# A change to a kernel

A Trainium2 kernel in raw Bass. Each change is traced through the code before it is run; then its result is given, and at the end why.

## The inputs

From the reference program:

~~~python
D_MODEL = 2048
BATCH = 1
SEQ = 256
DEPTH = 1
DEC_BATCH = 8
DEC_SEQ = 4
PAST_LEN = 1024
PAGE_SIZE = 128
HEAD_DIM = 64
MIX_A = D_MODEL // 2
H_A = MIX_A // HEAD_DIM
DIL_GROUPS = ((128, 1), (512, 4), (2048, 16))
WIN_MAX = 2048
N_BUCKETS = 32
MAX_DISTANCE = 2048
MIX_B = D_MODEL - MIX_A
H_B = 4
DV_B = MIX_B // H_B
DK_B = DV_B // 2
KEY_B = H_B * DK_B
GATE_RANK = 16
GATE_TAU = 16.0
GLA_CHUNK = 16
D_FF = ((8 * D_MODEL // 3 + 255) // 256) * 256
CONV_W = 3
EPS = 1e-6
ATTN_SCALE = HEAD_DIM ** -0.5
SPLIT_SIZES = (MIX_A, MIX_A, MIX_A, KEY_B, KEY_B, MIX_B, MIX_B, GATE_RANK)
IN_COLS = sum(SPLIT_SIZES)
kernel_name = 'hybrid_dilated_gla_convffn_step'
_drawn_inputs = setup_inputs
def setup_inputs(seed: int = 0) -> dict:
    key = jax.random.key(seed)
    ks = jax.random.split(key, 25)
    nrm = lambda i, shape, scale: scale * jax.random.normal(ks[i], shape, jnp.float32)
    gain = lambda i, shape: 1.0 + nrm(i, shape, 0.05)
    wbuf = min(WIN_MAX, PAST_LEN)
    return {
        'x_prompt': nrm(0, (BATCH, SEQ, D_MODEL), 1.0),
        'x_sample': nrm(1, (DEC_BATCH, DEC_SEQ, D_MODEL), 1.0),
        'cache_k_win': nrm(2, (DEPTH, DEC_BATCH, wbuf, H_A, HEAD_DIM), 1.0),
        'cache_v_win': nrm(3, (DEPTH, DEC_BATCH, wbuf, H_A, HEAD_DIM), 1.0),
        'state_gla': nrm(4, (DEPTH, DEC_BATCH, H_B, DK_B, DV_B), 1.0),
        'state_conv': nrm(5, (DEPTH, DEC_BATCH, CONV_W - 1, D_FF), 1.0),
        'c_prompt': nrm(6, (BATCH, D_MODEL), 1.0),
        'c_sample': nrm(7, (DEC_BATCH, D_MODEL), 1.0),
        'rel_bias': nrm(8, (N_BUCKETS, H_A), 0.5),
        'norm1_g': gain(9, (DEPTH, D_MODEL)),
        'norm2_g': gain(10, (DEPTH, D_MODEL)),
        'w_ada': nrm(11, (DEPTH, D_MODEL, 6 * D_MODEL), 0.5 * D_MODEL ** -0.5),
        'b_ada': nrm(12, (DEPTH, 6 * D_MODEL), 0.02),
        'w_in': nrm(13, (DEPTH, D_MODEL, IN_COLS), D_MODEL ** -0.5),
        'q_norm_g': gain(14, (DEPTH, HEAD_DIM)),
        'k_norm_g': gain(15, (DEPTH, HEAD_DIM)),
        'w_gate2': nrm(16, (DEPTH, GATE_RANK, KEY_B), GATE_RANK ** -0.5),
        'b_gate2': nrm(17, (DEPTH, KEY_B), 0.1),
        'a_out_g': gain(18, (DEPTH, HEAD_DIM)),
        'gla_out_g': gain(19, (DEPTH, DV_B)),
        'w_out': nrm(20, (DEPTH, D_MODEL, D_MODEL), D_MODEL ** -0.5),
        'w_up': nrm(21, (DEPTH, D_MODEL, 2 * D_FF), D_MODEL ** -0.5),
        'conv_w': nrm(22, (DEPTH, CONV_W, D_FF), CONV_W ** -0.5),
        'conv_b': nrm(23, (DEPTH, D_FF), 0.02),
        'w_down': nrm(24, (DEPTH, D_FF, D_MODEL), D_FF ** -0.5),
    }
def setup_inputs(seed=0):
    import zlib
    import numpy as np
    out = dict(_drawn_inputs(seed))
    spreads = {}
    factors = {'q_norm_g': 5.875, 'a_out_g': 5.344, 'gla_out_g': 8.0, 'conv_b': 27.297}
    for name, (base, spread) in spreads.items():
        noise = np.random.default_rng([zlib.crc32(name.encode()), seed]).standard_normal(out[name].shape)
        drawn = base * np.exp(spread * noise) if base else spread * noise
        out[name] = __import__('jax').numpy.asarray(drawn.astype(out[name].dtype))
    for name, factor in factors.items():
        out[name] = (out[name] * factor).astype(out[name].dtype)
    return out
~~~

## The kernel

This version passes the check below. Parts that the changes do not touch are left out, as marked.

~~~python
import math
from contextlib import ExitStack
import concourse.bass as bass
import numpy as np
from concourse import mybir
F32 = mybir.dt.float32
F32R = mybir.dt.float32r
ACT = mybir.ActivationFunctionType
ALU = mybir.AluOpType
AX_X = mybir.AxisListType.X
P = 128
D = 2048
SEQ = 256
NB, TS = 8, 4
NS = NB * TS
TOK = SEQ + NS
ROW = 320
PAST = 1024
H_A, HD = 16, 64
# ... lines 20 to 22 left out
D_FF = 5632
EPS = 1e-6
TAU = 16.0
KD = D // P
KF = D_FF // P
NC9 = 1 + NB
# ... lines 29 to 35 left out
SLOTS, SLOT = 4, 11 * 256
BUFS, CHUNK = 4, 1024
# ... lines 38 to 58 left out
def constants():
    parts = []
    def add(name, a):
        full = np.zeros((P, a.shape[1]), np.float32)
# ... lines 63 to 83 left out
    add("hot_s", np.concatenate(
        [np.concatenate([one_hot(PAST + k - pos), one_hot(k - a % TS)], 1) for k in t], 0))
    old = multiplicity(PAST + t[:, None] - pos[None])[r % TS]
    new = []
    for g in range(NB // 2):
        b = 2 * g + r // 64
        m = multiplicity((r % TS)[:, None] - (a % TS)[None])
# ... lines 91 to 96 stand in the diff
    k, n = D // (P * rows), w.shape[1] // columns
    return np.ascontiguousarray(w.reshape(k, rows, P, n, columns).transpose(3, 0, 2, 1, 4).reshape(n, k, P, rows * columns))
def weight_slabs(w_in, w_out, w_up, w_down, w_ada):
    early = np.arange(2 * D).reshape(2, KD // 4, 2, 256)
    early[:, 0] = early[:, 0].transpose(1, 0, 2).copy()
    first = column_blocks(w_in[0, 0:D, 2048:5120], 4, 512)[:, 0].reshape(6, P, 4, 512)
# ... lines 103 to 113 left out
    last = k[:, :, 4].transpose(0, 3, 6, 5, 1, 4, 2)
# ... lines 115 to 126 left out
        self.sem, self.names, self.at = sem, names, 0
    def step(self, name):
        assert self.names[self.at] == name, (self.names[self.at], name)
        self.at = (self.at + 1) % len(self.names)
        return self.sem, 1
    def upto(self, name, turn=0):
        return self.sem, (turn + 1) * len(self.names) + self.names.index(name) + 1
def build(nc, a, o, bias_rows):
    ctx = ExitStack()
    with ctx:
        def sb(name, shape):
            return ctx.enter_context(nc.sbuf_tensor(name, shape, F32))
        def sem(name):
            return ctx.enter_context(nc.semaphore(name))
# ... lines 141 to 145 left out
        ring = sb("ring", [P, SLOTS, SLOT])
        xT = sb("xT", [P, KD, TOK])
# ... lines 148 to 151 left out
        work = sb("work", [P, 2048])
        keep = CONST_LAYOUT["sum_groups"][0] + NC9
        con = sb("con", [P, keep])
        small = sb("small", [P, 313])
        c32 = sb("c32", [P, KD, 32])
# ... lines 157 to 167 left out
        mrow = sb("mrow", [P, 512])
# ... lines 169 to 175 left out
        weights_hi_lo = sb("weights_hi_lo", [P, 2 * BUFS * CHUNK])
        ps = ctx.enter_context(nc.psum_tensor("ps", [P, 8, 512], F32))
        def cview(name, rows=P):
            at, n = CONST_LAYOUT[name]
            return con[0:rows, at:at + n]
        ident, halves, ones = cview("ident"), cview("halves"), cview("ones")
# ... lines 182 to 190 stand in the diff
            at, n = CONST_LAYOUT[name]
# ... lines 192 to 200 stand in the diff
        btab = work[0:H_A, 0:512]
        rs = work[:, 656:944]
        bias_s = work[:, 1248:2016]
        wglr = kv_rows[:, :, :].rearrange("p a (k c) -> p (a k) c", c=32)
        stat = work[:, 2016:2032]
# ... lines 206 to 214 left out
        bias_p = work[:, 0:1024].rearrange("p (j e c) -> p j e c", j=2, e=2)
# ... lines 216 to 255 left out
        yst = work[:, 0:1152].rearrange("p (n c) -> p n c", n=4)
        HOMES = 22
        full = [sem(f"slot_full{s}") for s in range(SLOTS)]
        unit_in = [sem(f"cache_unit_in{h}") for h in range(HOMES)]
        raw_used = sem("raw_slabs_used")
# ... lines 261 to 267 stand in the diff
        lo_done = sem("chunks_lo")
        used = sem("chunks_used")
        tile_done = sem("first_tiles_summed")
        part_a, part_v = sem("first_partial_sums_kept"), sem("second_partial_sums_kept")
        tile_a, tile_v = sem("first_tiles_kept"), sem("second_tiles_kept")
        act_hi, act_lo = sem("act_hi"), sem("act_lo")
        x_in = [sem(f"x_half_in{n}") for n in range(2)]
        con_in, c_in, vec_in, rel_in, temp_in, gates_in, vrow_in = (
            sem(n) for n in ("con_in", "c_in", "vec_in", "rel_in", "temp_in", "gates_in", "vrow_in"))
        btab_out = sem("bias_table_out")
        biasp_in = [sem(f"bias_pair_in{j}") for j in range(2)]
        pool_turns, row_turns, copy_turns = sem("pool_turns"), sem("row_turns"), sem("copy_turns")
        k_out, v_out = sem("new_keys_out"), sem("v_rows_out")
        stp_out = sem("prompt_state_out")
        conv_out = sem("conv_rows_out")
        y_out = [sem(f"y_tiles_out{h}") for h in range(2)]
# ... lines 284 to 300 stand in the diff
        NG = [st("norm1_groups", "m", "s", "r0", "r1", "r2", "r3"), st("norm2_groups", "m", "s", "t0", "t1", "t2", "t3")]
        NS_ = [st("norm1_scale", "scale"), st("norm2_scale", "scale")]
        NL = [st("norm1_lower", "l0", "l1", "l2", "l3"), st("norm2_lower", "l0", "l1", "l2", "l3")]
        AT = st("ada_tensor", "turn_a", "turn_b")
        AA = st("ada_scalar", "rows_a", "rows_b")
        AV = st("ada_vector", "mod")
        AF = st("first_ada_vector", "mod")
        NF = st("second_half_norm", "scale", "m", "s")
# ... lines 309 to 312 left out
        TO = st("pair_output", "out")
        TQ = st("pair_squares", "squares")
        TV = st("pair_vector", "ms", "q", "k", "samples", "biased", "max",
# ... lines 316 to 319 left out
        SQ = st("sample_queries", "qd")
        SV = st("sample_vector", "biased", "max", "recip", "norm")
        SU = st("sample_rows_back", "out")
# ... lines 323 to 325 left out
        BV = st("late_ada_vector", "mod0", "mod1")
        RT = st("gla_tensor", "z", "vrows", "att_s", *(f"att{i}" for i in range(4)), "kdrows",
                *(f"att{i}" for i in range(4, 8)), "state", "os_rows", "att_turned", "o", "states0", "states1", "sum")
        RV = st("gla_vector", "z", "la", "cum", "rb", "dq", "dd", "zero_att", "qp", "qe", "ke", "kd",
                *(f"ki{i}" for i in range(4)), *(f"ki{i}" for i in range(4, 8)), "kdr", "v_lo", "att", "att_s", "kd_hi", "kd_lo", "kdm",
                "state0", "state_half", "state1")
        RN = st("gla_output", "ms", "o0", "o1")
        RG = st("gla_gated", "o")
# ... lines 334 to 338 left out
        OL = st("gated_lower", *(f"l{k}" for k in range(4)))
        OA = st("onorm_scalar", "sq0", "sq1", "ln0", "rs0", "hi0", "ln1", "rs1", "hi1")
        OV = st("onorm_vector", "ms0", "done0", "ms1", "lo0", "done1", "lo1")
        UV = st("out_vector", *(x for n in range(4) for x in (f"s{n}", f"u{n}")))
        FV = st("up_vector", "hist", "a0", "b0", "conv0", "act0", "a1", "b1", "conv1", "last", "act1")
        FA = st("up_scalar", "g0", "silu0", "g1", "silu1")
        FZ = st("first_fills", "keep", "zero_qd", "zero")
        DV_ = st("down_vector", "s0", "u0", "s1", "u1")
        DE = st("last_odd_vector", "s", "u")
        SL_IN, SL_OUT, SL_UP, SL_DOWN = 32, 128, 160, 248
        CH_IN, CH_OUT, CH_UP, CH_DOWN = 0, 96, 128, 304
        RAW_ADA2, RAW_OUT = 32, 64
        LATE_CHUNKS = (2, 4, 3, 5)
# ... lines 352 to 357 left out
        first_rows = [rows_hi_lo[:, c:c + 2048].rearrange("p (k c) -> p k c", k=4) for c in (640, 2688, 5760, 7808)]
        def slab(s, k, c):
            return ring[:, s, 0:k * c].rearrange("p (k c) -> p k c", k=k)
# ... lines 361 to 375 left out
        UNITS = list(range(24, 40, 2))
# ... lines 377 to 404 left out
        def in_slab(w):
            return 2 * (w % 2), 16 * (w // 2) + 32
# ... lines 407 to 415 left out
            return ps[:, 0:2, :] if e % 2 else ps[:, 2:4, :]
        def out_slab(w):
# ... lines 418 to 429 stand in the diff
            before = LEAD_HOMES[0:a].count(kind) // 2
            if kind == "S":
# ... lines 432 to 477 left out
        @block.sync
        def _(sp):
# ... lines 480 to 489 stand in the diff
            def half_loads(w, columns, chunks, which=range(8)):
                for s in which:
# ... lines 492 to 502 stand in the diff
                    e, c = CHUNKS[2 * w]
                    sp.dma_start(ring[:, slot, 0:2048], a["w_in_early"][(UNITS[e] - 16) // 4, c]).then_inc(full[slot], 16)
                else:
                    half_load(w_in, w % 2, UNITS[w // 2] // 2, slot)
            def out_half(w):
                n, c = out_chunk(2 * w)
                sp.wait_ge(lo_done, CH_OUT + 2 * w - 2)
                half_load(w_out, c // 2, n, out_slab(w)[0])
            def last_load(z):
                src = w_ada[:, z % KD, D * LATE_CHUNKS[2 + z // KD]:D * LATE_CHUNKS[2 + z // KD] + D]
# ... lines 513 to 515 left out
                if spare:
                    sp.dma_start(gate_rows[:, at, :], src).then_inc(gate_in[at], 16)
                else:
                    sp.dma_start(ring[:, at, 0:D], src).then_inc(full[at], 16)
            def lead_load(a):
                sp.wait_ge(raw_used, lead_freed(a))
                ada_load(8 + a)
            def late_load(r):
# ... lines 524 to 552 stand in the diff
            def unit_used(x):
                g, k = x // 20, x % 20
                return SB.upto(f"s{(k - 2) % 10}", g) if k < 10 else SO.upto(f"t{(k - 10) // 2}", g)
            def cache_load(x):
                if x < 8:
                    sp.wait_ge(s0_out, 128)
                    sp.wait_ge(raw_used, RAW_OUT - 1 if x < 3 else RAW_OUT)
# ... lines 560 to 573 left out
                src = a["cache_k_win"][g, k] if k < 10 else a["cache_v_win"][g, k - 10]
# ... lines 575 to 638 left out
            with sp.Fori(0, 4) as i:
                for s in range(8):
                    kg, h = s // 2, s % 2
                    sp.wait_ge(lo_done, i * 24 + (CH_DOWN + 6 * kg + 3 * h - 6))
                    sp.dma_start(ring[:, s % SLOTS, :], w_down[bass.ds(i * 2 + h, 1), kg].rearrange("a p c -> p (a c)")
                                 ).then_inc(full[s % SLOTS], 16)
            sp.wait_ge(*DE.upto("u", 0))
            sp.dma_start(o["y"][:, 15], yst[:, 3]).then_inc(last_odd_out, 16)
            for s, n in ((conv_out, 16), (k_out, 128), (v_out, 256), (stp_out, 64), (s0_out, 128), (y_out[0], 64),
                         (y_out[1], 48), (last_even_out, 16), (last_odd_out, 16)):
# ... lines 649 to 667 stand in the diff
            pool.wait_ge(*PV_.upto("bias_p"))
# ... lines 669 to 687 left out
            with pool.Fori(0, PAIRS // 2) as i:
                for j in range(2):
# ... lines 690 to 701 left out
                    cols = bass.ds(p * P, P)
# ... lines 703 to 714 left out
            for i in range(4):
                for h in range(2 if i < 3 else 1):
                    pool.wait_ge(*DV_.upto(f"u{h}", i))
# ... lines 718 to 720 left out
        def _(pe):
            mm, turn = nc.tensor.matmul, nc.tensor.transpose
# ... lines 723 to 749 stand in the diff
                mm(ps[0:H_A, 6, :], relb[0:NBUCK, :], tview("hot_p", NBUCK), start=True,
                   stop=True).then_inc(*PT_.step("bias_p"))
                pe.wait_ge(*PV_.upto("rel_rows"))
                pe.wait_ge(*AF.upto("mod", 0))
                mm(ps[:, 5, :], rel_rows, tview("hot_s", P)[:, 0:512], start=True, stop=True)
# ... lines 755 to 775 stand in the diff
                              start=(s % 4 == 0), stop=(s % 4 == 3))
                last.then_inc(raw_used, 1)
            def tile_slab(bank, k, rows):
                for g in range(4):
                    last = mm(ps[32 * g:32 * g + 32, bank, :], c32[:, k, :], rows[:, 512 * g:512 * g + 512],
# ... lines 781 to 787 left out
            def early_slab(s):
                i, half = s // 8, s // 4 % 2
                if s == 8:
                    pe.wait_ge(*PV_.upto("bias_s"))
# ... lines 792 to 799 stand in the diff
                    pe.wait_ge(*AV.upto("mod", i - 1))
# ... lines 801 to 821 stand in the diff
            idle_products(6, 4)
            def three(out, w_hi, w_lo, x_hi, x_lo, start, stop):
                mm(out, w_hi, x_hi, start=start, stop=False)
                mm(out, w_hi, x_lo, start=False, stop=False)
                return mm(out, w_lo, x_hi, start=False, stop=stop)
            def late_ada(r):
                G = r // KD
                slot, landed = late_slab(r)
# ... lines 830 to 836 left out
            def last_slab(z):
                spare, at, landed = last_home(z)
# ... lines 839 to 1060 left out
            def out_product(m):
# ... lines 1062 to 1076 left out
                if m % 2 == 0 and e >= 2:
                    pe.wait_ge(*UV.upto(f"u{(e - 2) % 4}", (e - 2) // 4))
                for k in range(4):
                    if m == 0 and k == 2:
                        pe.wait_ge(*OL.upto("l1"))
                    for t in range(2):
                        w = slice(256 * k + P * t, 256 * k + P * t + P)
# ... lines 1084 to 1091 stand in the diff
                elif j < CH_OUT:
                    in_chunk(j)
                if j == 25:
                    gate_rank()
                if j - 1 in ADA_AT[3::4]:
                    half = ADA_AT[3::4].index(j - 1)
# ... lines 1098 to 1200 left out
                if m == 29:
                    late_turn(2)
# ... lines 1203 to 1210 stand in the diff
            def last_slabs(i, u):
# ... lines 1212 to 1254 left out
                                    last.then_inc(last_even_done, 1)
                            last.then_inc(used, 1)
# ... lines 1257 to 1283 stand in the diff
                f(r, r, ACT.Ln).then_inc(*NA[n].step("ln"))
                act.wait_ge(*NA[n].upto("ln"))
                f(r, r, ACT.Exp, scale=-0.5).then_inc(*NA[n].step("rs"))
            def norm_hi(j, tiles=range(4)):
                for k in tiles:
# ... lines 1289 to 1301 left out
            def hi(i, j, slabs, chunks, turn=16, n=CHUNK, loads=None):
                at = up_chunk(i, j)
                s = at // 2
                act.wait_ge(full[s % SLOTS], i * (loads or 2 * turn) + (slabs // SLOTS + s // SLOTS + 1) * 16 - odd_less(s % SLOTS))
                act.wait_ge(used, i * turn + (chunks + j + 1))
                f(whi[:, j % BUFS, 0:n], ring[:, s % SLOTS, n * (at % 2):n * (at % 2) + n],
# ... lines 1308 to 1314 stand in the diff
                    return
                rows = slab(slot, 4, 512) if j < SPLIT else slab(slot, 8, 256)
                f(whi[:, j % BUFS, :].rearrange("p (k c) -> p k c", k=4), in_chunk_of(rows, j),
                  ACT.Copy).then_inc(hi_done, 1)
            def late_rows(G):
                act.wait_ge(raw_used, RAW_ADA2 + KD * G + KD)
# ... lines 1321 to 1323 left out
                f(mrow[:, :], ps[:, (3, 3, 5, 6)[G], :], ACT.Copy).then_inc(*BS.step(f"rows{G % 2}"))
            def spent(i, chunks, j):
                act.wait_ge(used, i * 16 + (chunks + BUFS + j))
            def ada_rows(i, half):
                act.wait_ge(raw_used, 8 * i + 4 * half + 4)
# ... lines 1329 to 1337 stand in the diff
                act.wait_ge(tile_done, 3 * j + r + 1)
                if j >= 2:
                    act.wait_ge(*PV_.upto("bias_s"))
# ... lines 1341 to 1613 left out
            act.wait_ge(*FV.upto("act1", 10))
            for i in range(4):
                down_turn(i, 24 + LEAD if i < 3 else 24)
            act.wait_ge(*DV_.upto("u1", 3))
            act.dma_start(o["y"][:, 14], yst[:, 2]).then_inc(last_even_out, 16)
# ... lines 1619 to 1632 stand in the diff
                dve.wait_ge(rel_in, 64)
                for t in range(TS):
                    b = slice(32 * t, 32 * t + 32)
                    dst = rel_rows[b, :].rearrange("p (n u j r t) -> p n u j r t", n=2, u=2, j=2, r=4)
                    src = relb[b, :].rearrange("p (j u r) -> p u j r", j=2, u=2)
                    for n in range(2):
                        for u in range(2):
                            last = v.tensor_copy(dst[:, n, u, :, :, t], src[:, u])
                last.then_inc(*PV_.step("rel_rows"))
            def biases():
# ... lines 1643 to 1645 left out
                ms = tview("mult_s", P)
                v.tensor_tensor(bias_s[:, 0:512], ps[:, 5, :], ms[:, 0:512], ALU.add)
                v.tensor_tensor(bias_s[:, 512:CK], ps[:, 3, 0:P], ms[:, 512:CK], ALU.add).then_inc(*PV_.step("bias_s0"))
# ... lines 1649 to 1657 left out
            def out_lo(m):
                slot = out_slab(m // 2)[0]
# ... lines 1660 to 1662 left out
            def gated_lo(k):
                rows = slice(8 + 2 * k, 10 + 2 * k)
# ... lines 1665 to 1667 left out
            def late_mod(G):
                t = KD * LATE_CHUNKS[G]
                src = ps[:, 3 if G < 2 else 7, 0:KD * NC9].rearrange("p (n c) -> p n c", n=KD)
                bias = small[:, BA + t:BA + t + KD].rearrange("p (n a) -> p n a", a=1)
                dve.wait_ge(*BT.upto(*late("turn", G)))
                v.tensor_tensor(modT[:, t:t + KD, :], src, bias.to_broadcast([P, KD, NC9]),
                                ALU.add).then_inc(*BV.step(f"mod{G % 2}"))
            def spent(i, chunks, j):
                dve.wait_ge(used, i * 16 + (chunks + BUFS + j))
            def mod(i):
                for t in (4 * i, KD + 4 * i):
                    src = ps[:, 5 + t // KD, 0:4 * NC9].rearrange("p (n c) -> p n c", n=4)
# ... lines 1680 to 1705 stand in the diff
                scale = modT[:, scl + k0:scl + k0 + m, :]
                v.scalar_tensor_tensor(out=scale, in0=scale, scalar=1.0, in1=gain, op0=ALU.add,
# ... lines 1708 to 1714 stand in the diff
                return hraw[:, k0:k0 + n, SEQ:TOK].rearrange("p k (b t) -> p k b t", t=TS)
            def by_batch(t, n):
                return modT[:, t:t + n, 1:NC9].rearrange("p k (b a) -> p k b a", a=1).to_broadcast([P, n, NB, TS])
            def norm2_scaled(n):
                if n == 0:
                    dve.wait_ge(*NS_[1].upto("scale"))
# ... lines 1721 to 1801 left out
            def in_lo(j):
                slot = in_slab(j // 2)[0]
                if j < HALVED:
                    dve.wait_ge(hi_done, CH_IN + j + 1)
                    v.tensor_tensor(wlo[:, j % BUFS, :], ring[:, slot, CHUNK * (j % 2):CHUNK * (j % 2) + CHUNK],
                                    whi[:, j % BUFS, :].bitcast(F32), ALU.subtract).then_inc(lo_done, 1)
                    return
                rows = slab(slot, 4, 512) if j < SPLIT else slab(slot, 8, 256)
                dve.wait_ge(hi_done, CH_IN + j + 1)
# ... lines 1811 to 1837 stand in the diff
                else:
                    dve.wait_ge(used, CH_IN + BUFS + j + 1)
# ... lines 1840 to 1847 left out
            in_lo(2)
# ... lines 1849 to 1864 stand in the diff
            in_lo(7)
            def early_copy(j):
                dve.wait_ge(used, CH_IN + BUFS + j + 1)
                n, c = CHUNKS[j]
                for t in range(2):
                    tile, bank = UNITS[n] + t, early_banks(j)[t]
# ... lines 1871 to 1977 left out
                    v.tensor_scalar(rso, ps[:, 4, 0:TOK], 1 / DV, EPS, ALU.mult, ALU.add).then_inc(*RN.step("ms"))
# ... lines 1979 to 1996 left out
                    v.tensor_tensor(sqqk, qk, qk, ALU.mult).then_inc(*TQ.step("squares"))
                if r == 1:
                    dve.wait_ge(*TS_.upto("sums", p))
                    v.tensor_scalar(rsqk, ps[:, 4:6, 0:TOK], 1 / HD, EPS, ALU.mult, ALU.add).then_inc(*TV.step("ms"))
# ... lines 2001 to 2118 left out
                v.tensor_scalar(sc, sc, stat[:, 2:3], None, ALU.mult).then_inc(*SV.step("norm"))
# ... lines 2120 to 2210 left out
                    norm2_add((j - 22) // 2)
            norm2_add(6)
# ... lines 2213 to 2219 stand in the diff
                norm2_samples(j)
                if j:
# ... lines 2222 to 2340 left out
_OUTS = [("y", (P, KD, TOK)), ("new_k", (PAIRS, P, TOK)), ("new_v_p", (SEQ, 1024)),
         ("new_gla_p", (H_B, DK, DV)), ("new_conv", (P, KF, 2 + 2 * NB)), ("new_v_s", (NS, 1024)),
         ("new_gla_s", (NB, H_B, DK, DV))]
def kernel(**inputs):
    import concourse.bacc as bacc
    from concourse.bass_utils import run_bass_kernel_spmd
# ... lines 2347 to 2352 stand in the diff
    for name, x in {**inputs, **laid}.items():
        x = np.ascontiguousarray(x)
# ... lines 2355 to 2370 left out
~~~

## The check

Each version is built for the chip and then run in the instruction-level simulator with its race detector on. The run must end, and the outputs must be finite and agree with the reference within bounds. A version can fail by a data race, a semaphore race, a deadlock, NaN or inf, wrong values, a read of memory that it has not written, or a refusal by the build. The simulator fills memory that was never written with NaN and refuses most reads of bytes that still belong to an earlier tile. The race detector takes semaphore waits and drains, with what follows from them, as order. Queue order serves between TensorE's matmuls and transposes, except in the row-tile case below; on another engine it does not order a compute instruction's write after an earlier compute instruction's read, whatever the distance. It also counts as data races, when nothing orders them, two engines on one PSUM bank and 32-partition quadrant, reads included; two matmuls from different row tiles of one tiling mode into one bank and quadrant; and two Pool instructions in which different Q7 cores both read or both write the same 16 partitions, the cores being counted from each operand's start partition. A wait on an engine's compute instruction covers its earlier compute instructions. Most reads of SBUF or PSUM bytes last written under another tensor's name are refused, padding included.

## Change 1, to the kernel above

~~~diff
--- before.py
+++ after.py
@@ -91,6 +91,15 @@
         new.append(np.where(b[:, None] == a[None] // TS, m, NEG))
     add("mult_s", np.concatenate([old] + new, 1).astype(np.float32))
     return np.concatenate(parts, 1)
+def token_tiles(prompt, sample):
+    rows = np.concatenate([prompt.reshape(-1, D), sample.reshape(-1, D)], 0)
+    return np.ascontiguousarray(rows.reshape(-1, KD, P).transpose(2, 1, 0))
+def vector_columns(v):
+    rows = [v[n].reshape(-1, P) for n in ("norm1_g", "norm2_g", "b_ada")]
+    rows += [v["conv_w"][0, n].reshape(-1, P) for n in range(3)] + [v["conv_b"].reshape(-1, P)]
+    rows += [np.tile(v[n].reshape(1, HD), (1, P // HD)) for n in ("q_norm_g", "k_norm_g", "a_out_g")]
+    rows += [v[n].reshape(-1, P) for n in ("gla_out_g", "b_gate2")]
+    return np.ascontiguousarray(np.concatenate(rows, 0).T)
 def channel_tiles(x):
     return np.ascontiguousarray(x.reshape(-1, KF, P).transpose(2, 1, 0))
 def column_blocks(w, rows, columns):
@@ -182,9 +191,8 @@
         causal, causal_s, own_batch = cview("causal"), cview("causal_s", NS), cview("own_batch")
         sum_groups = cview("sum_groups")
         projf = proj[:, :, :].rearrange("p n c -> p (n c)")
-        xr = projf[:, 0:3 * D].rearrange("p (t d) -> p t d", t=3)
-        crow = projf[0:NC9, 6144:6144 + D]
-        vrow = projf[:, 8192:8704].rearrange("p (t d) -> p t d", t=4)
+        open_rows = [projf[:, c:c + 2048].rearrange("p (k c) -> p k c", k=4) for c in (4608, 6656)]
+        cond = projf[:, 8704:8704 + KD * NC9].rearrange("p (k c) -> p k c", k=KD)
         c0, cn = CONST_LAYOUT["hot_p"][0], CONST_LAYOUT["mult_s"]
         temp = projf[:, 4608:4608 + cn[0] + cn[1] - c0]
         def tview(name, rows):
@@ -192,9 +200,8 @@
             return temp[0:rows, at - c0:at - c0 + n]
         relb = projf[:, 11300:11316]
         rel_rows = projf[:, 11328:11456]
-        x_squares = projf[:, 11520:12544]
-        diag = projf[:, 12544:12928].rearrange("p (t c) -> p t c", t=3)
-        x_sums, roots = projf[:, 12928:12934], projf[:, 12936:12939]
+        sq1 = [projf[:, t:t + 2 * TOK].rearrange("p (n c) -> p n c", n=2) for t in (8864, 9440, 10016, 10592, 11520, 12096)]
+        sq1[4:4] = [work[:, t:t + 2 * TOK].rearrange("p (n c) -> p n c", n=2) for t in (0, 944)]
         sq2 = [work[:, t:t + 2 * TOK].rearrange("p (n c) -> p n c", n=2) for t in (0, 944)]
         lead_rows = [ring[:, :, 2048:2560], projf[:, 40 * TOK:40 * TOK + 2048].rearrange("p (k c) -> p k c", k=4)]
         hraw = projf[:, 0:KD * TOK].rearrange("p (n c) -> p n c", n=KD)
@@ -261,7 +268,9 @@
         gate_in = [sem(f"gate_slab_in{s}") for s in range(4)]
         lead_in = [sem(f"lead_slab_in{s}") for s in range(2)]
         first_in = [sem(f"first_slab_in{s}") for s in range(4)]
-        fill_c = sem("condition_zeroed")
+        fill_c, fill_warm = sem("condition_zeroed"), sem("warm_rows_filled")
+        open_in = [sem(f"opening_slab_in{s}") for s in range(2)]
+        half_in = [sem(f"first_half_slab_in{w}") for w in range(2)]
         last_even_done = sem("last_even_tile_summed")
         last_even_out, last_odd_out = sem("last_even_tile_out"), sem("last_odd_tile_out")
         hi_done = sem("chunks_hi")
@@ -284,17 +293,14 @@
         s0_in, s0_out = sem("state_in"), sem("state_out")
         hist_in = sem("history_in")
         st = lambda name, *names: Steps(sem(name), *names)
-        PT_ = st("prep_tensor", *(f"x{k}" for k in range(6)), "c", "x6", "x7", "vectors",
-                 *(f"x{k}" for k in range(8, KD)), "bias_p", "bias_s")
-        PV_ = st("prep_vector", *(f"x{k}" for k in range(6)), "c", "x6", "x7", "vectors",
-                 *(f"x{k}" for k in range(8, KD)), "zero_rel", "rel_rows", "bias_p",
-                 "bias_s0", "bias_s")
+        PT_ = st("prep_tensor", "bias_p", "bias_s")
+        PV_ = st("prep_vector", "zero_rel", "rel_rows", "bias_p", "bias_s0", "bias_s")
         PA_ = st("prep_scalar", "silu_c")
-        NT = [st("norm1_tensor", "roots"), st("norm2_tensor", "s6", "s7")]
-        NA = [st("norm1_scalar", *(f"q{n}" for n in range(6)), "ln", "rs"),
+        NT = [st("norm1_tensor", "s6", "s7"), st("norm2_tensor", "s6", "s7")]
+        NA = [st("norm1_scalar", *(f"q{n}" for n in range(8)), "ln", "rs"),
               st("norm2_scalar", *(f"q{n}" for n in range(8)), "ln", "rs")]
-        NM = [st("norm1_mean", "zero", "sum", "ms", "diag", "rs"), st("norm2_mean", "ms")]
-        NQ = st("norm2_added", *(f"a{n}" for n in range(1, 7)))
+        NM = [st("norm1_mean", "ms"), st("norm2_mean", "ms")]
+        NQ = [st(f"norm{n}_added", *(f"a{n}" for n in range(1, 7))) for n in (1, 2)]
         NX = st("norm2_scaled", *(f"x{n}" for n in range(8)))
         NP = st("norm1_rooted", *(f"t{j}" for j in range(4)))
         NH = [st("norm1_upper", "h0", "h1", "h2", "h3"), st("norm2_upper", "hs", "h0", "h1", "h2", "h3")]
@@ -418,12 +424,14 @@
             t = SL_OUT + 2 * w
             return t % SLOTS, t // SLOTS * 16 + 16 - EVEN_LESS
         ADA_AT = [4 + s // 2 for s in range(8)] + [s // 2 * 2 + 1 for s in range(8, 22)] + [22, 22]
-        LATE_AT = [23 + r // 2 * 4 for r in range(32)]
+        LATE_AT = [24 + r // 2 * 4 for r in range(32)]
         def late_slab(r):
             return 1 + 2 * (r % 2), 16 * (r // 2) + 16 * 7
         def ada_home(s):
+            if s < 2:
+                return 3, s, 16
             if s < 4:
-                return 0, (0, 2, 1, 3)[s], 16
+                return 0, (1, 3)[s - 2], 16
             if s < 8:
                 return 1, (1, 3, 0, 2)[s - 4], 16
             a, kind = s - 8, LEAD_HOMES[s - 8]
@@ -480,10 +488,10 @@
             def ada_load(s):
                 i = s // 8
                 place, slot, _ = ada_home(s)
-                dst = slab(slot, 4, 512) if place == 0 else (first_rows, lead_rows)[place - 1][slot]
+                dst = slab(slot, 4, 512) if place == 0 else (first_rows, lead_rows, open_rows)[place - 1][slot]
                 src = a["w_ada_early"][4 * (s // 4 % 2) + i, s % 4]
                 sp.dma_start(dst, src.rearrange("p (k c) -> p k c", k=4)
-                             ).then_inc((full, first_in, lead_in)[place][slot], 16)
+                             ).then_inc((full, first_in, lead_in, open_in)[place][slot], 16)
             def half_load(w, s, column, slot):
                 sp.dma_start(ring[:, slot, 0:2048], w[bass.ds(column, 1), s % 2].rearrange("a p c -> p (a c)")
                              ).then_inc(full[slot], 16)
@@ -492,11 +500,14 @@
                     sp.wait_ge(lo_done, chunks + 2 * s - 6)
                     half_load(w, s, columns[s // 2], s % SLOTS)
             def in_load(w):
+                slot = in_slab(w)[0]
                 if w < 2:
-                    sp.wait_ge(raw_used, w + 1)
-                else:
-                    sp.wait_ge(lo_done, CH_IN + 2 * w - 2)
-                slot = in_slab(w)[0]
+                    for h in range(2):
+                        cols = slice(CHUNK * h, CHUNK * h + CHUNK)
+                        sp.dma_start(ring[:, slot, cols], a["w_in_first"][w][:, cols]
+                                     ).then_inc(full[slot] if h else half_in[w], 16)
+                    return
+                sp.wait_ge(lo_done, CH_IN + 2 * w - 2)
                 if w < HALVED // 2:
                     sp.dma_start(ring[:, slot, 0:2048], a["w_in_first"][w]).then_inc(full[slot], 16)
                 elif w < SPLIT // 2:
@@ -524,29 +535,28 @@
                 at, slot = D * LATE_CHUNKS[r // KD], late_slab(r)[0]
                 sp.wait_ge(raw_used, RAW_ADA2 + r - 1 if r >= 2 else RAW_ADA2 - 3 + r)
                 sp.dma_start(ring[:, slot, 0:D], w_ada[:, r % KD, at:at + D]).then_inc(full[slot], 16)
+            for slot in (0, 2):
+                sp.sem_inc(full[slot], 16)
             sp.dma_start(con[:, :], a["tables"][:, 0:keep]).then_inc(con_in, 16)
             for n in range(2):
-                cols = slice(D // 2 * n, D // 2 * n + D // 2)
-                sp.dma_start(xr[:, 0:2, cols], a["x_prompt"][0].rearrange("(t p) d -> p t d", p=P)[:, :, cols]
-                             ).then_inc(x_in[n], 16)
-                sp.dma_start(xr[0:NS, 2, cols], a["x_sample"].rearrange("b t d -> (b t) d")[:, cols]).then_inc(x_in[n], 16)
-            for s in range(3):
+                tiles = slice(8 * n, 8 * n + 8)
+                sp.dma_start(xT[:, tiles, :], a["x"][:, tiles]).then_inc(x_in[n], 16)
+            for s in range(4):
                 ada_load(s)
             in_load(0)
-            for s in range(3, 6):
-                ada_load(s)
+            ada_load(4)
+            ada_load(5)
             in_load(1)
-            for s in range(6, 8):
-                ada_load(s)
+            ada_load(6)
+            ada_load(7)
+            in_load(2)
             sp.wait_ge(raw_used, 3)
             ada_load(8)
-            in_load(2)
             sp.wait_ge(raw_used, 4)
             ada_load(9)
             in_load(3)
             ada_load(10)
-            sp.wait_ge(*NT[0].upto("roots"))
-            sp.wait_ge(*NM[0].upto("diag"))
+            sp.wait_ge(*NT[0].upto("s7"))
             ada_load(11)
             lead_load(4)
             lead_load(5)
@@ -649,19 +659,9 @@
                 sp.wait_ge(s, n)
         @block.gpsimd
         def _(pool):
-            for dst, src in [
-                    (vrow[0:16, 0, :], a["norm1_g"]), (vrow[16:32, 0, :], a["norm2_g"]), (vrow[32:128, 0, :], a["b_ada"]),
-                    (vrow[0:44, 1, :], a["conv_w"][0, 0:1, :]), (vrow[44:88, 1, :], a["conv_w"][0, 1:2, :]),
-                    (vrow[0:44, 2, :], a["conv_w"][0, 2:3, :]), (vrow[44:88, 2, :], a["conv_b"]),
-                    (vrow[3:5, 3, :], a["gla_out_g"]), (vrow[5:9, 3, :], a["b_gate2"])]:
-                pool.dma_start(dst, src.rearrange("a (n p) -> (a n) p", p=P)).then_inc(vec_in, 16)
-            for j, name in enumerate(("q_norm_g", "k_norm_g", "a_out_g")):
-                for e in range(2):
-                    pool.dma_start(vrow[j:j + 1, 3, HD * e:HD * e + HD], a[name]).then_inc(vec_in, 16)
             for t in range(4):
                 pool.dma_start(relb[32 * t:32 * t + 32, :], a["rel_bias"]).then_inc(rel_in, 16)
-            pool.wait_ge(*PT_.upto("x15"))
-            pool.wait_ge(*NA[0].upto("q5"))
+            pool.wait_ge(raw_used, 4)
             c1 = CONST_LAYOUT["hot_s"][0]
             pool.dma_start(temp[0:NBUCK, 0:c1 - c0], a["tables"][0:NBUCK, c0:c1]).then_inc(temp_in, 16)
             pool.dma_start(temp[:, c1 - c0:], a["tables"][:, c1:cn[0] + cn[1]]).then_inc(temp_in, 16)
@@ -723,27 +723,6 @@
             for s_ in (PT_, *NT, AT, BT, GT, TS_, TT, SB, SO, RT, OT):
                 pe.sem_inc(s_.sem, len(s_.names))
             pe.sem_inc(used, BUFS)
-            pe.wait_ge(con_in, 16)
-            def condition_turns():
-                pe.wait_ge(*PA_.upto("silu_c"))
-                for k in range(KD):
-                    last = turn(ps[:, 4, NC9 * k:NC9 * k + NC9], crow[:, P * k:P * k + P], ident[0:NC9, 0:NC9])
-                last.then_inc(*PT_.step("c"))
-            def vectors():
-                pe.wait_ge(vec_in, 16 * 15)
-                pe.wait_ge(*PV_.upto("c"))
-                for t, (n, c) in enumerate(((128, 0), (88, 128), (88, 216), (9, 304))):
-                    last = turn(ps[:, 4, c:c + n], vrow[0:n, t, :], ident[0:n, 0:n])
-                last.then_inc(*PT_.step("vectors"))
-            def x_turns(k):
-                if k in (0, 8):
-                    pe.wait_ge(x_in[k // 8], 32)
-                if k >= 3:
-                    pe.wait_ge(*PV_.upto(f"x{k - 3}"))
-                for t in range(3):
-                    n = P if t < 2 else NS
-                    last = turn(ps[:, k % 3, P * t:P * t + n], xr[0:n, t, P * k:P * k + P], ident[0:n, 0:n])
-                last.then_inc(*PT_.step(f"x{k}"))
             def biases():
                 pe.wait_ge(temp_in, 32)
                 pe.wait_ge(rel_in, 64)
@@ -755,21 +734,15 @@
                 pe.wait_ge(*AA.upto("rows_a", 0))
                 mm(ps[:, 3, 0:160], rel_rows, tview("hot_s", P)[:, 512:672], start=True,
                    stop=True).then_inc(*PT_.step("bias_s"))
-            def norm_roots():
-                pe.wait_ge(*NM[0].upto("diag"))
-                pe.wait_ge(*PV_.upto("vectors"))
-                for t in range(3):
-                    n = P if t < 2 else NS
-                    last = mm(ps[:, 4, P * t:P * t + n], ones[0:n, :], diag[0:n, t, 0:n], start=True, stop=True)
-                last.then_inc(*NT[0].step("roots"))
-            def idle_products(bank, n):
+            def idle_products(bank, n, rows=con):
                 for _ in range(n):
-                    mm(ps[:, bank, 0:256], ident, con[:, 0:256], start=True, stop=True)
-            def norm2_sum(n):
-                pe.wait_ge(*(NQ.upto("a6") if n == 6 else NA[1].upto("q7")))
+                    mm(ps[:, bank, 0:256], rows[:, 0:P], rows[:, 0:256], start=True, stop=True)
+            def norm_sum(norm, n):
+                pe.wait_ge(*(NQ[norm].upto("a6") if n == 6 else NA[norm].upto("q7")))
+                squares = sq2[n % 2] if norm else sq1[0 if n == 6 else 7]
                 for k in range(2):
-                    last = mm(ps[:, 4, 0:TOK], ones, sq2[n % 2][:, k, :], start=(n + k == 6), stop=(n + k == 8))
-                last.then_inc(*NT[1].step(f"s{n}"))
+                    last = mm(ps[:, 4, 0:TOK], ones, squares[:, k, :], start=(n + k == 6), stop=(n + k == 8))
+                last.then_inc(*NT[norm].step(f"s{n}"))
             def ada_slab(bank, s, rows):
                 for k in range(4):
                     last = mm(ps[32 * k:32 * k + 32, bank, :], c32[:, 4 * (s % 4) + k, :], rows[:, k, :],
@@ -792,8 +765,9 @@
                 if i and s % 4 == 0:
                     pe.wait_ge(*AA.upto("rows_b" if half else "rows_a", i - 1))
                 place, slot, landed = ada_home(s)
-                pe.wait_ge((full, first_in, lead_in)[place][slot], landed)
-                ada_slab(7 if half else 3, s, slab(slot, 4, 512) if place == 0 else (first_rows, lead_rows)[place - 1][slot])
+                pe.wait_ge((full, first_in, lead_in, open_in)[place][slot], landed)
+                ada_slab(7 if half else 3, s,
+                         slab(slot, 4, 512) if place == 0 else (first_rows, lead_rows, open_rows)[place - 1][slot])
             def early_turn(i, half):
                 pe.wait_ge(*AA.upto("rows_b" if half else "rows_a", i))
                 if half == 0:
@@ -801,21 +775,17 @@
                 elif i == 0:
                     pe.wait_ge(*PV_.upto("bias_p"))
                 ada_turn(6 if half else 5).then_inc(*AT.step("turn_b" if half else "turn_a"))
-            idle_products(6, 6)
-            for k in range(8):
-                x_turns(k)
-                if k == 5:
-                    condition_turns()
-            vectors()
+            pe.wait_ge(fill_warm, 1)
+            idle_products(6, 14, mrow)
+            pe.wait_ge(con_in, 16)
+            pe.wait_ge(*PA_.upto("silu_c"))
             early_slab(0)
-            for k in range(8, KD):
-                x_turns(k)
-                if k == 11:
-                    early_slab(1)
-                if k == 13:
-                    norm_roots()
+            idle_products(6, 3)
+            early_slab(1)
+            norm_sum(0, 6)
+            norm_sum(0, 7)
             early_slab(2)
-            idle_products(6, 2)
+            idle_products(6, 3)
             early_slab(3)
             idle_products(6, 1)
             early_turn(0, 0)
@@ -1084,8 +1054,7 @@
                         last = three(banks[:, t, 0:TOK], whi[:, out_buf(m), w], wlo[:, out_buf(m), w],
                                      hhi[:, 4 * c + k, :], hlo[:, 4 * c + k, :], m % 2 + k == 0, m % 2 + k == 4)
                 last.then_inc(used, 1)
-            pe.wait_ge(*PV_.upto("x15"))
-            pe.wait_ge(*NM[0].upto("rs"))
+            pe.wait_ge(*NM[0].upto("ms"))
             for j in range(LAST):
                 if j < HALVED:
                     half_chunk(j)
@@ -1203,8 +1172,8 @@
             for z in range(KD, KD + 3):
                 last_slab(z)
                 if z == KD:
-                    norm2_sum(6)
-            norm2_sum(7)
+                    norm_sum(1, 6)
+            norm_sum(1, 7)
             for z in range(KD + 3, KD + 6):
                 last_slab(z)
             pe.wait_ge(*NM[1].upto("ms"))
@@ -1257,27 +1226,22 @@
         @block.scalar
         def _(act):
             f = nc.scalar.activation
-            for r, name in ((slice(0, 1), "c_prompt"), (slice(1, NC9), "c_sample")):
-                act.dma_start(crow[r, :], a[name]).then_inc(c_in, 16)
+            act.dma_start(cond, a["c"]).then_inc(c_in, 16)
+            act.dma_start(small[:, :], a["vectors"]).then_inc(vec_in, 16)
             for s_ in (PA_, *NA, *NH, AA, BS, GA, TA, SA, RA, RS, OG, OA, FA):
                 act.sem_inc(s_.sem, len(s_.names))
-            act.wait_ge(c_in, 32)
-            f(crow, crow, ACT.Silu).then_inc(*PA_.step("silu_c"))
+            act.wait_ge(c_in, 16)
+            act.wait_ge(fill_c, 1)
+            f(c32[:, :, 0:NC9], cond, ACT.Silu).then_inc(*PA_.step("silu_c"))
             act.preload_act_table_set(LN_EXP)
             def norm_squares():
-                act.wait_ge(*NM[0].upto("zero"))
-                for n in range(2):
-                    act.wait_ge(x_in[n], 32)
-                    for t in range(3):
-                        m, q = P if t < 2 else NS, 3 * n + t
-                        if q:
-                            act.wait_ge(*NA[0].upto(f"q{q - 1}"))
-                        f(x_squares[0:m], xr[0:m, t, D // 2 * n:D // 2 * n + D // 2], ACT.Square,
-                          accum_out=x_sums[0:m, 2 * t + n:2 * t + n + 1]).then_inc(*NA[0].step(f"q{q}"))
+                for n in range(8):
+                    act.wait_ge(x_in[n // 4], 16)
+                    f(sq1[n], xT[:, 2 * n:2 * n + 2, :], ACT.Square).then_inc(*NA[0].step(f"q{n}"))
             def norm2_square(n):
                 act.wait_ge(*UV.upto(f"u{n % 4}", 2 + n // 4))
                 if n >= 2:
-                    act.wait_ge(*NQ.upto(f"a{n - 1}"))
+                    act.wait_ge(*NQ[1].upto(f"a{n - 1}"))
                 f(sq2[n % 2], xT[:, 2 * n:2 * n + 2, :], ACT.Square).then_inc(*NA[1].step(f"q{n}"))
             def root(n, r):
                 act.wait_ge(*NM[n].upto("ms"))
@@ -1308,7 +1272,10 @@
                   ACT.Copy).then_inc(hi_done, 1)
             def in_hi(j):
                 slot, landed = in_slab(j // 2)
-                act.wait_ge(full[slot], landed)
+                if j in (0, 2):
+                    act.wait_ge(half_in[j // 2], 16)
+                else:
+                    act.wait_ge(full[slot], landed)
                 act.wait_ge(used, CH_IN + j + 1)
                 if j < HALVED:
                     f(whi[:, j % BUFS, :], ring[:, slot, CHUNK * (j % 2):CHUNK * (j % 2) + CHUNK], ACT.Copy).then_inc(hi_done, 1)
@@ -1329,9 +1296,9 @@
                 act.wait_ge(*AT.upto("turn_a" if half else "turn_b", i - 1 + half))
                 f(mrow[:, :], ps[:, 7 if half else 3, :], ACT.Copy).then_inc(*AA.step("rows_b" if half else "rows_a"))
             norm_squares()
-            root(0, roots)
+            root(0, rs)
+            ada_rows(0, 0)
             in_hi(0)
-            ada_rows(0, 0)
             norm_hi(0, (0, 1))
             in_hi(1)
             def half_copy(j, r):
@@ -1619,14 +1586,10 @@
         @block.vector
         def _(dve):
             v = nc.vector
-            for s_ in (PV_, *NM, *NG, *NS_, NP, *NL, AV, BV, AF, NF, TQ, TV, TO, SQ, SV, SU, RV, RN, RG, OL, OV, UV, NQ, NX, FV, FZ, DV_, DE):
+            for s_ in (PV_, *NM, *NG, *NS_, NP, *NL, AV, BV, AF, NF, TQ, TV, TO, SQ, SV, SU, RV, RN, RG, OL, OV, UV, *NQ, NX, FV, FZ, DV_, DE):
                 dve.sem_inc(s_.sem, len(s_.names))
+            v.memset(mrow[:, :], 1.0).then_inc(fill_warm, 1)
             v.memset(c32[:, :, :], 0.0).then_inc(fill_c, 1)
-            v.memset(x_sums, 0.0).then_inc(*NM[0].step("zero"))
-            dve.wait_ge(fill_c, 1)
-            def x_copy(k):
-                dve.wait_ge(*PT_.upto(f"x{k}"))
-                v.tensor_copy(xT[:, k, :], ps[:, k % 3, 0:TOK]).then_inc(*PV_.step(f"x{k}"))
             def rel_copies():
                 v.memset(rel_rows, 0.0).then_inc(*PV_.step("zero_rel"))
                 dve.wait_ge(*PV_.upto("zero_rel"))
@@ -1680,26 +1643,17 @@
                     bias = small[:, t + BA:t + BA + 4].rearrange("p (n a) -> p n a", a=1)
                     last = v.tensor_tensor(modT[:, t:t + 4, :], src, bias.to_broadcast([P, 4, NC9]), ALU.add)
                 last.then_inc(*AV.step("mod"))
-            def norm_sums():
-                dve.wait_ge(*NA[0].upto("q5"))
-                halves_of = x_sums.rearrange("p (t n) -> p t n", n=2)
-                v.tensor_tensor(roots, halves_of[:, :, 0], halves_of[:, :, 1], ALU.add).then_inc(*NM[0].step("sum"))
-                dve.wait_ge(*NM[0].upto("sum"))
-                v.tensor_scalar(roots, roots, 1 / D, EPS, ALU.mult, ALU.add).then_inc(*NM[0].step("ms"))
-            def norm_diagonals():
-                dve.wait_ge(*NA[0].upto("rs"))
-                for t in range(3):
-                    last = v.tensor_scalar(diag[:, t, :], ident, roots[:, t:t + 1], None, ALU.mult)
-                last.then_inc(*NM[0].step("diag"))
-            def norm_roots():
-                dve.wait_ge(*NT[0].upto("roots"))
-                v.tensor_copy(rs, ps[:, 4, 0:TOK]).then_inc(*NM[0].step("rs"))
+            def norm_add(n):
+                dve.wait_ge(*NA[0].upto(f"q{n}"))
+                if n > 1:
+                    dve.wait_ge(*NQ[0].upto(f"a{n - 1}"))
+                v.tensor_tensor(sq1[0], sq1[0], sq1[n], ALU.add).then_inc(*NQ[0].step(f"a{n}"))
             def norm2_add(n):
                 dve.wait_ge(*NA[1].upto(f"q{n}"))
-                v.tensor_tensor(sq2[n % 2], sq2[n % 2], sq2[1 - n % 2], ALU.add).then_inc(*NQ.step(f"a{n}"))
-            def norm2_mean():
-                dve.wait_ge(*NT[1].upto("s7"))
-                v.tensor_scalar(rs, ps[:, 4, 0:TOK], 1 / D, EPS, ALU.mult, ALU.add).then_inc(*NM[1].step("ms"))
+                v.tensor_tensor(sq2[n % 2], sq2[n % 2], sq2[1 - n % 2], ALU.add).then_inc(*NQ[1].step(f"a{n}"))
+            def norm_mean(n):
+                dve.wait_ge(*NT[n].upto("s7"))
+                v.tensor_scalar(rs, ps[:, 4, 0:TOK], 1 / D, EPS, ALU.mult, ALU.add).then_inc(*NM[n].step("ms"))
             def norm_scale(n, k0, m):
                 scl, g = (KD, N1) if n == 0 else (4 * KD, N2)
                 gain = small[:, g + k0:g + k0 + m].rearrange("p (k a) -> p k a", a=1).to_broadcast([P, m, NC9])
@@ -1708,7 +1662,7 @@
                                        op1=ALU.mult).then_inc(*NS_[n].step("scale"))
             def norm_rooted(j):
                 r = rs.rearrange("p (a c) -> p a c", a=1).to_broadcast([P, 4, TOK])
-                dve.wait_ge(*NM[0].upto("rs"))
+                dve.wait_ge(*NA[0].upto("rs"))
                 v.tensor_tensor(hraw[:, 4 * j:4 * j + 4, :], xT[:, 4 * j:4 * j + 4, :], r,
                                 ALU.mult).then_inc(*NP.step(f"t{j}"))
             def samples(k0, n):
@@ -1811,27 +1765,17 @@
                 v.tensor_tensor(wlo[:, j % BUFS, :].rearrange("p (k c) -> p k c", k=4), in_chunk_of(rows, j),
                                 whi[:, j % BUFS, :].bitcast(F32).rearrange("p (k c) -> p k c", k=4),
                                 ALU.subtract).then_inc(lo_done, 1)
-            for k in range(KD):
-                x_copy(k)
-                if k == 5:
-                    dve.wait_ge(*PT_.upto("c"))
-                    v.tensor_copy(c32[:, :, 0:NC9], ps[:, 4, 0:KD * NC9].rearrange("p (k c) -> p k c", k=KD)
-                                  ).then_inc(*PV_.step("c"))
-                if k == 7:
-                    dve.wait_ge(*PT_.upto("vectors"))
-                    v.tensor_copy(small[:, :], ps[:, 4, 0:313]).then_inc(*PV_.step("vectors"))
-                if k == 9:
-                    norm_sums()
-                if k == 11:
-                    norm_diagonals()
-                if k == 13:
-                    norm_roots()
+            for n in range(1, 7):
+                norm_add(n)
+            norm_mean(0)
+            rel_copies()
+            dve.wait_ge(vec_in, 16)
             norm_rooted(0)
+            norm_rooted(1)
             in_lo(0)
             half_mod(0)
             half_norm(0)
             in_lo(1)
-            rel_copies()
             def half_copy(j, r):
                 if r < 3:
                     dve.wait_ge(tile_done, 3 * j + r + 1)
@@ -1849,16 +1793,15 @@
             in_lo(3)
             half_copy(1, 1)
             half_copy(1, 3)
-            norm_rooted(1)
+            norm_rooted(2)
             biases()
-            norm_rooted(2)
+            norm_rooted(3)
             half_copy(2, 1)
             in_lo(4)
             half_copy(2, 3)
             half_mod(1)
             half_norm(1)
             in_lo(5)
-            norm_rooted(3)
             half_copy(4, 1)
             half_copy(4, 3)
             in_lo(6)
@@ -2213,7 +2156,7 @@
             late_mod(2)
             for j in range(LEAD):
                 lo(0, j, CH_UP)
-            norm2_mean()
+            norm_mean(1)
             dve.wait_ge(*NX.upto("x7"))
             dve.wait_ge(*NA[1].upto("rs"))
             for j in range(4):
@@ -2347,6 +2290,8 @@
     nc = bacc.Bacc("TRN2", target_bir_lowering=False, num_devices=1, dynamic_dma_scratch_size=8192)
     tables, gates = constants(), gate_tables(inputs["w_in"], inputs["w_gate2"])
     laid = {"tables": tables, "gates": gates, "state_conv": channel_tiles(inputs["state_conv"]),
+            "x": token_tiles(inputs["x_prompt"], inputs["x_sample"]),
+            "c": token_tiles(inputs["c_prompt"], inputs["c_sample"]), "vectors": vector_columns(inputs),
             "cache_k_win": key_units(inputs["cache_k_win"]), "cache_v_win": value_units(inputs["cache_v_win"]),
             **weight_slabs(*(inputs[n] for n in ("w_in", "w_out", "w_up", "w_down", "w_ada")))}
     arrays, a, o = {}, {}, {}
~~~

### Trace

1. Hunks in order.
 - Host helpers `token_tiles`, `vector_columns`.
 - `xr`, `crow`, `vrow` replaced by `open_rows` (projf 4608, 6656) and `cond` (8704).
 - `x_squares`, `diag`, `x_sums`, `roots` replaced by `sq1[0..7]` in projf and `work`.
 - New semaphores `fill_warm`, `open_in`, `half_in`.
 - Shorter PT_/PV_/NM[0]; NT[0] becomes s6, s7; NA[0] q0..q7; NQ becomes a list.
 - `LATE_AT` starts at 24; `ada_home` puts slabs 0, 1 in `open_rows`, 2, 3 in ring slots 1, 3.
 - `in_load` splits w<2 into halves.
 - SP: `sem_inc` of `full[0]`, `full[2]`, x straight into `xT`, new load order.
 - Pool: vector loads removed, temp waits `raw_used` 4.
 - PE: transposes removed, warm products on `mrow`, `norm_sum`.
 - ACT: loads c and vectors, silu into `c32`, squares into `sq1`, `root(0, rs)`, `half_in` wait.
 - DVE: fills, `norm_add`, `norm_mean`, moved `rel_copies` and `norm_rooted`.
 - `laid` gains x, c, vectors.

2. Host layouts. `reshape(-1, KD, P).transpose(2, 1, 0)` gives [128, 16, 288] for x, prompt rows first, samples in (b t) order as before, and [128, 16, 9] for c. These match `xT[:, tiles, :]` and `cond`. `vector_columns` rows: 16+16+96 = 128; three conv_w taps of 44 reach 260; conv_b reaches 304; three tiled head gains 304..306; gla_out_g 256/128 = 2 rows; b_gate2 512/128 = 4. The total is 313, the columns of `small`, in the order the removed transposes gave (0, 128, 216, 304). Values agree.

3. Address map of projf. hraw 0..4608; open_rows 4608..6656 and 6656..8704; cond 8704..8848; sq1[0..3] 8864, 9440, 10016, 10592, ending 11168; relb 11300..11316; rel_rows 11328..11456; after the insertion at index 4, sq1[4] and sq1[5] are work 0..576 and 944..1520, and sq1[6], sq1[7] are projf 11520..12096..12672. rs is work 656..944, between the two work pieces. The eight pieces are disjoint. sq1[6..7] share bytes with `lead_rows[1]`, and temp at 4608 shares with `open_rows`; both need order.

4. Does temp arrive while open rows are read? Pool waits `raw_used` 4; slabs 0 and 1 are counts 1 and 2. A wait on a PE instruction covers earlier ones. The tables known by use are roughly 512 + 672 + 640 columns, far short of 8864. Closed.

5. Does a lead slab overwrite sq1[6..7] early? `early_slab(2)`, count 3, comes after both `norm_sum` calls on PE, so the first `sp.wait_ge(raw_used, 3)` already follows s7; PE waited on a6 and q7 before its reads. `ada_load(11)` waits s7 besides. DVE's read of sq1[6] is a6, covered. Closed, whichever lead home each slab has.

6. Norm arithmetic. `norm_add(n)` for n = 1..6 waits q{n} and, past the first, a{n-1}; sq1[0] then holds pairs 0 to 6. `norm_sum(0, 6)` waits a6 and uses sq1[0]; `norm_sum(0, 7)` waits q7 and uses sq1[7]. n+k runs 6, 7, 7, 8, so start is true once and stop once in bank 4. The sum has all 16 tiles. `norm_mean(0)` writes rs after s7, ACT roots it in place after "ms", `norm_rooted` waits "rs". q0 to q3 wait `x_in[0]`, q4 to q7 `x_in[1]`, so DVE's read of `xT` after "rs" is ordered behind both DMAs.

7. Later writes to work. DVE in `biases` may write btab over sq1[4] and writes bias_s from 1248 over sq1[5]. Queue order does not order a write after a read on DVE, but DVE itself waits a4 and a5 in `norm_add(5)` and `norm_add(6)`, and s7. Closed.

8. Fills. ACT waits `fill_c` before `f(c32[:, :, 0:NC9], cond, ACT.Silu)`; PE waits silu_c before `early_slab(0)`, so columns 9..31 of `c32` are zero and ordered. `mrow` is filled, `fill_warm` waited, then 14 products write bank 6. ACT's next write of `mrow` follows `raw_used` 4, hence the reads. Operands are [128,128] and [128,256], legal. With `rows=con` the stationary becomes con's first 128 columns instead of `ident`; if another table stood there, bank 6 would hold other numbers, but these products are scratch and `biases` restarts the rows it uses. The layout line is left out.

9. Ring and semaphores. `in_slab(0)` is slot 0, landed 32: `sem_inc` 16 plus the second half's 16. `in_hi(0)` waits `half_in[0]` 16, `in_hi(1)` waits `full[0]` 32. w = 1: slot 2, likewise. Could another increment meet that 32? `in_load(2)` on slot 0 waits `lo_done` 2, behind `in_lo(1)`, behind `in_hi(1)`. No. Slots 1 and 3 keep one 16 each from slabs 2 and 3. The Trainium skill on DMA advises a dedicated semaphore that is 0 at first DMA use; here it holds 16. The increment comes from the issuing SP queue, and 32 needs both contributions, so the count itself is unambiguous; a builder objection remains a small risk.

10. Can the new SP order deadlock? SP issues slabs 0..7 and both first loads without a wait, then stops for `lo_done` 2. That needs `in_lo(1)`, after `half_norm(0)`, after `early_turn(0, 0)`, after slabs 0..3 and `ada_rows(0, 0)`. ACT reaches it through `root(0, rs)`, which needs s7: of SP's loads, PE needs only the tables, slabs 0, 1 and x. `norm_hi` before `in_hi(1)` needs `half_norm(0)`, which DVE issues after `in_lo(0)`; `in_hi(0)` is ahead of it on ACT. DVE's `rel_copies` needs only four Pool DMAs issued at once. No cycle. `in_load(3)` waits `lo_done` 4, from `in_lo(3)`, placed before `biases`; its data is w = 1, already issued.

11. `LATE_AT` moves from 23..83 to 24..84, below CH_OUT 96. Does some SP or ACT order depend on 23? `late_load(2)` waits `raw_used` 33, and the interleaving with `in_load`, and the calls of `late_rows`, are left out. The first late slabs, now at j = 24, come after the last early turn (j-1 = 22, so j = 23). No fault is shown.

12. Banks. Bank 4 is written by `norm_sum` and read by `norm_mean`; PE waits NM[0] "ms" before the chunk loop, and between them touches only 3, 5 and 6. The x15 wait removed from PE before the chunk loop guarded banks 0 to 2, which nothing now uses before. DVE reads `small` after `vec_in` 16; `con` reaches DVE through s7, since PE waited `con_in`.

13. Step orders. q0..q7, ln, rs; s6, s7; a1..a6; t0..t3; zero_rel, rel_rows, bias_p: all stepped as listed. `NQ[1]` replaces each shown use, and `*NQ` sits in DVE's initial increments. `norm_rooted(3)` now runs earlier than before, into hraw tiles 12..15, which hold nothing else.

14. Weighing. No certain fault was met. The riskiest new access is the `lead_rows[1]` load over sq1[6..7], closed by `sp.wait_ge(raw_used, 3)` behind `norm_sum(0, 7)`. What remains open is the left-out interleaving around `LATE_AT` and the preloaded DMA semaphores. A pass is expected.

Verdict before the run: it passes the check (chance of passing: 80 in 100).

### Result

The version passed the check. It also gave the right result on a Trainium2 chip.

## Why change 1 passed

A near version failed with a semaphore race:

~~~text
SemaphoreRace: Activation (I-12748) waits for semaphore $100 slot_full0 >= 16, which can be met by SP (I-59) (incremented it to 16) and also by SP (I-60) (incremented it to 32): on hardware the wait may pass after either.
~~~

From that version to this one:

~~~diff
--- before.py
+++ after.py
@@ -271,4 +271,5 @@
         fill_c, fill_warm = sem("condition_zeroed"), sem("warm_rows_filled")
         open_in = [sem(f"opening_slab_in{s}") for s in range(2)]
+        half_in = [sem(f"first_half_slab_in{w}") for w in range(2)]
         last_even_done = sem("last_even_tile_summed")
         last_even_out, last_odd_out = sem("last_even_tile_out"), sem("last_odd_tile_out")
@@ -504,5 +505,6 @@
                     for h in range(2):
                         cols = slice(CHUNK * h, CHUNK * h + CHUNK)
-                        sp.dma_start(ring[:, slot, cols], a["w_in_first"][w][:, cols]).then_inc(full[slot], 16)
+                        sp.dma_start(ring[:, slot, cols], a["w_in_first"][w][:, cols]
+                                     ).then_inc(full[slot] if h else half_in[w], 16)
                     return
                 sp.wait_ge(lo_done, CH_IN + 2 * w - 2)
@@ -534,4 +536,6 @@
                 sp.wait_ge(raw_used, RAW_ADA2 + r - 1 if r >= 2 else RAW_ADA2 - 3 + r)
                 sp.dma_start(ring[:, slot, 0:D], w_ada[:, r % KD, at:at + D]).then_inc(full[slot], 16)
+            for slot in (0, 2):
+                sp.sem_inc(full[slot], 16)
             sp.dma_start(con[:, :], a["tables"][:, 0:keep]).then_inc(con_in, 16)
             for n in range(2):
@@ -1269,5 +1273,8 @@
             def in_hi(j):
                 slot, landed = in_slab(j // 2)
-                act.wait_ge(full[slot], landed if j >= 4 else 16 * (j % 2) + 16)
+                if j in (0, 2):
+                    act.wait_ge(half_in[j // 2], 16)
+                else:
+                    act.wait_ge(full[slot], landed)
                 act.wait_ge(used, CH_IN + j + 1)
                 if j < HALVED:
~~~

The place most likely to break was the split first load, where two DMAs fill one ring slot and ScalarE may use the first half before the second has landed.

In the near version both halves raised `full[slot]`, and ScalarE waited `16 * (j % 2) + 16`, so 16 for the first half. The message says this: `slot_full0 >= 16` "can be met by SP (I-59)" and "also by SP (I-60)". The two halves are those two DMAs: in the printed order of the loads, and without the `sem_inc`, they are the first two increments of `full[0]`, to 16 and to 32. Reaching 16 therefore did not say which half had landed.

This version gives the first half its own semaphore, `half_in[w]`, which receives a single DMA increment, and `in_hi(0)` and `in_hi(2)` wait on it. `in_hi(1)` and `in_hi(3)` wait `full[slot]` at `landed`, 32 for slot 0. That count needs both `sp.sem_inc(full[slot], 16)` and the second half's 16, so it cannot be met early. The `sem_inc` only keeps the later counts of slots 0 and 2 unchanged.

The rule comes from the message. The Trainium skill's DMA page supports it: two DMAs in flight on one semaphore can let a wait pass before the first has fully landed, so each in-flight slot needs its own.

The trace in hindsight. Step 9 decided it: it counted 16 plus 16 on `full[0]`, put the first half on `half_in[0]`, and asked whether another increment could meet the 32. It did not say that sharing one semaphore is what would fail; it treated the preset 16 as the doubt, and step 14 ranked the `lead_rows[1]` overlap as riskiest.

Step 4's "roughly 512 + 672 + 640 columns" is an estimate, because the table layout is left out. Step 11 rested on left-out interleaving. The pass settles, for this check, the open doubts about `LATE_AT` and the preset semaphores; the chip run also gave the right result.

To carry over. When one load is split into two DMAs so that a reader can start on the first part, check that the first part's wait is on a semaphore that the second DMA does not also raise, unless the second DMA's increment is ordered after that wait or after the first DMA's increment.
